# A change to a kernel

A Trainium2 kernel in raw Bass. Each change is traced through the code before it is run; then its result is given, and at the end why.

## The inputs

From the reference program:

~~~python
D_MODEL = 2048
BATCH = 1
SEQ = 256
DEPTH = 1
ATTN_HEADS = 8
ATTN_HEAD_DIM = 128
ATTN_WIDTH = ATTN_HEADS * ATTN_HEAD_DIM
DILATED_PATTERNS = ((128, 1), (512, 4), (2048, 16))
Q_BLOCK = 128
ROPE_THETA = 500000.0
ROT_DIM = ATTN_HEAD_DIM // 4
HGRN_HEADS = 8
HGRN_EXPAND = 128
HGRN_HEAD_V = 128
HGRN_KEY_WIDTH = HGRN_HEADS * HGRN_EXPAND
HGRN_VAL_WIDTH = HGRN_HEADS * HGRN_HEAD_V
HGRN_CHUNK = 64
MIX_WIDTH = ATTN_WIDTH + HGRN_VAL_WIDTH
IN_WIDTH = 3 * ATTN_WIDTH + 2 * HGRN_KEY_WIDTH + 2 * HGRN_VAL_WIDTH
D_FF = 5632
CONV_WIDTH = 3
N_MOD = 6
EPS = 1e-6
kernel_name = "hybrid_dilated_swa_hgrn2_convffn_adaln"
_drawn_inputs = setup_inputs
def setup_inputs(seed: int = 0) -> dict:
    key = jax.random.key(seed)
    ks = jax.random.split(key, 16)
    f32 = jnp.float32
    nrm = lambda k, shape, s: jax.random.normal(k, shape, f32) * s
    x = jax.random.normal(ks[0], (BATCH, SEQ, D_MODEL), f32)
    c = jax.random.normal(ks[1], (BATCH, D_MODEL), f32)
    offset = jax.random.randint(ks[2], (BATCH, 1), 0, 1024, dtype=jnp.int32)
    positions = offset + jnp.arange(SEQ, dtype=jnp.int32)[None, :]
    return {
        "x": x,
        "c": c,
        "positions": positions,
        "w_ada": nrm(ks[3], (DEPTH, D_MODEL, N_MOD * D_MODEL), 0.5 * D_MODEL ** -0.5),
        "b_ada": nrm(ks[4], (DEPTH, N_MOD * D_MODEL), 0.01),
        "norm1_w": 1.0 + nrm(ks[5], (DEPTH, D_MODEL), 0.02),
        "w_in": nrm(ks[6], (DEPTH, D_MODEL, IN_WIDTH), D_MODEL ** -0.5),
        "lb_logits": nrm(ks[7], (DEPTH + 1, HGRN_KEY_WIDTH), 0.5),
        "gnorm_w": 1.0 + nrm(ks[8], (DEPTH, HGRN_HEAD_V), 0.02),
        "w_out": nrm(ks[9], (DEPTH, MIX_WIDTH, D_MODEL), MIX_WIDTH ** -0.5),
        "norm2_w": 1.0 + nrm(ks[10], (DEPTH, D_MODEL), 0.02),
        "w_up": nrm(ks[11], (DEPTH, D_MODEL, 2 * D_FF), D_MODEL ** -0.5),
        "conv_w": nrm(ks[12], (DEPTH, CONV_WIDTH, 2 * D_FF), CONV_WIDTH ** -0.5),
        "conv_b": nrm(ks[13], (DEPTH, 2 * D_FF), 0.01),
        "w_down": nrm(ks[14], (DEPTH, D_FF, D_MODEL), D_FF ** -0.5),
        "final_norm_w": 1.0 + nrm(ks[15], (D_MODEL,), 0.02),
    }
def setup_inputs(seed=0):
    import zlib
    import numpy as np
    out = dict(_drawn_inputs(seed))
    spreads = {}
    factors = {'b_ada': 5.189,
     'norm1_w': 8.0,
     'lb_logits': 7.013,
     'gnorm_w': 8.0,
     'norm2_w': 8.0,
     'conv_b': 39.506,
     'final_norm_w': 7.547}
    for name, (base, spread) in spreads.items():
        noise = np.random.default_rng([zlib.crc32(name.encode()), seed]).standard_normal(out[name].shape)
        drawn = base * np.exp(spread * noise) if base else spread * noise
        out[name] = __import__('jax').numpy.asarray(drawn.astype(out[name].dtype))
    for name, factor in factors.items():
        out[name] = (out[name] * factor).astype(out[name].dtype)
    return out
~~~

## The kernel

This version passes the check below. Parts that the changes do not touch are left out, as marked.

~~~python
from contextlib import ExitStack
import numpy as np
import concourse.bass as bass
from concourse import mybir
F32 = mybir.dt.float32
F32R = mybir.dt.float32r
U8 = mybir.dt.uint8
I32 = mybir.dt.int32
ALU = mybir.AluOpType
ACT = mybir.ActivationFunctionType
AX = mybir.AxisListType
P = 128
SEQ, D, FF = 256, 2048, 5632
KT = D // P
TB = SEQ // P
# ... lines 16 to 21 stand in the diff
UW = 512
UK = 2
RING = 4
AHEAD = RING
AW = D // 2
HQ, HF, HG, AQ, AK = 0, 8, 16, 24, 32
# ... lines 28 to 30 left out
COLUMN = {"aq": 0, "ak": 1024, "av": 2048, "hq": 3072, "hf": 4096, "hi": 5120, "hg": 6144}
SLOT = {"aq": AQ, "ak": AK, "hq": HQ, "hf": HF}
# ... lines 33 to 35 left out
EARLY = 3
CHUNK = (4, 4, 4, 2, 2)
# ... lines 38 to 42 left out
BANK = [(2, 0, 4)[n] if n < EARLY else n % 2 * 2 for n in range(NG)]
def unit_of(u):
    if u < EARLY_UNITS:
        m = max(m for m in range(CHUNKS) if U0[m] <= u)
        pairs = CHUNK[m] // UK
# ... lines 48 to 59 left out
HGRN_AT = [8 * (3 + hd) for hd in range(HEADS)]
ATT_AT = (71, 81, 90, 91, 98, 100, 106, 107)
ATT_S = (7, 7, 5, 7, 5, 7, 5, 7)
ATT_O = (7, 7, 4, 6, 4, 6, 4, 6)
ATT_BUF = (0, 0, 1, 0, 1, 0, 1, 0)
ROPE_OF = (("aq", 0), ("ak", 0), ("aq", 1), ("ak", 1))
ROPES = tuple(8 * GROUP[key] + 8 for key in ROPE_OF)
OUT_PAIRS = (0, 1, 2, 4, 5, 3, 6, 7)
# ... lines 68 to 70 left out
    at = [EARLY_UNITS - 4 + k for k in range(4)]
# ... lines 72 to 83 left out
GATE_OF = (2, 3, 0, 1)
# ... lines 85 to 108 left out
class Steps:
    def __init__(self, eng, sem):
        self.eng, self.sem, self.n, self.base = eng, sem, 0, 0
    def do(self, ins):
        ins.then_inc(self.sem, 1)
        self.n += 1
    def wait(self, but=0):
        self.eng.wait_ge(self.sem, self.base + self.n - but)
    def then(self, ins):
        self.do(ins)
        self.wait()
# ... lines 120 to 122 left out
        assert self.n == self.per, (self.n, self.per)
        self.base, self.n = 0, self.start + times * self.per
def constants():
# ... lines 126 to 139 stand in the diff
    x_tok = x.rearrange("o (b p) d -> p (o b) d", p=P)
    out_tok = out.rearrange("o (b p) d -> p (o b) d", p=P)
    x1_dram = nc.dram_tensor("x1_spill", (P, TB, D), F32, kind="Internal").ap()
    with ExitStack() as ctx:
        def at(off, name, shape, dt=F32):
            return nc.alloc_sbuf_tensor_at(name, [P] + shape, dt, offset=BASE + off)
        def sem(name):
            return ctx.enter_context(nc.semaphore(name))
        BASE = 16512
        K = 1024
        wraw = at(0, "wraw", [RING, UK, UW])
# ... lines 151 to 155 left out
        xr = at(64 * K, "xr", [TB, D])
        g2b = at(80 * K, "g2b", [D])
        fnb = at(88 * K, "fnb", [D])
        Z = 96 * K
        pc = at(Z, "pc", [PC_RING, 2, CT * P])
        junk = at(Z + 48 * K, "junk", [D])
        x0 = at(Z + 56 * K, "x0", [TB, D])
        rows = at(Z + 73 * K + 512, "rows", [5, P])
        diag0 = at(Z + 88 * K + 512, "diag0", [TB, P])
        acc_c = at(Z + 94 * K, "acc_c", [2, 2, CT * P])
        htmp0 = at(Z + 48 * K, "htmp0", [4, SEQ])
# ... lines 167 to 179 stand in the diff
        turn0 = at(Z + 88 * K + 512, "turn0", [SEQ])
        turn1 = at(Z + 89 * K + 512, "turn1", [SEQ])
        rtmp = at(Z + 90 * K + 512, "rtmp", [2, SEQ])
        osq = at(Z + 92 * K + 512, "osq", [TB, DH])
# ... lines 184 to 189 left out
        x1 = at(Z + 40 * K, "x1", [TB, D])
        ytmp = at(Z + 69 * K, "ytmp", [UW])
# ... lines 192 to 203 left out
        junk2 = at(Z + 88 * K, "junk2", [UW])
        xsq = at(Z + 96 * K, "xsq", [UW])
        Q = Z + 104 * K
# ... lines 207 to 213 stand in the diff
        small = at(Q + K + 4 * NPRM + 28, "small", [256])
# ... lines 215 to 221 stand in the diff
        csilu = small[:, 0:16]
        A1, B1, A2, B2 = (small[:, 16 + 16 * j:32 + 16 * j] for j in range(4))
        lb, one_lb, lbm = small[:, 80:88], small[:, 88:96], small[:, 96:104]
        lbe = small[:, 104:120]
        ss, rstd = small[:, 120:122], small[:, 122:124]
# ... lines 227 to 238 left out
        bank = ctx.enter_context(nc.psum_tensor("bank", [P, 8, 512], F32))
        ps = [bank[:, b, :] for b in range(8)]
        col2 = [ps[SUM_BANK[hh]][:, 400 + 8 * hh:408 + 8 * hh] for hh in range(6)]
        s_in = sem("s_in")
# ... lines 243 to 246 left out
        s_lvm = sem("s_lvm")
# ... lines 248 to 253 left out
        s_diag0 = sem("s_diag0")
# ... lines 255 to 260 left out
        s_ev = sem("s_ev")
# ... lines 262 to 272 left out
        s_v = sem("s_v")
# ... lines 274 to 290 left out
        s_sw = sem("s_sw")
        s_turned = sem("s_turned")
        s_rope = sem("s_rope")
# ... lines 294 to 301 stand in the diff
        s_mB = sem("s_mB")
        s_cross = sem("s_cross")
        s_crossC = sem("s_crossC")
        s_o = sem("s_o")
        s_oc = sem("s_oc")
# ... lines 307 to 345 left out
        def ev(n):
            return 2 * n + 2
        first_of = [0]
        for l in range(LEVELS - 1):
# ... lines 350 to 358 stand in the diff
            def load_first(i):
                if i >= PC_RING:
                    if i - PC_RING in PC_OF_PE:
# ... lines 362 to 365 left out
                src = w_ada[row:row + P, 0:2 * D].rearrange("p (m n) -> p m n", m=2)[:, :, CH0[m] * P:CH0[m + 1] * P]
                sp.dma_start(pc[:, i % PC_RING, :, 0:CHUNK[m] * P], src).then_inc(s_pc[i % PC_RING], 16)
            def load(v, src):
                if v >= RING:
                    sp.wait_ge(s_lo, v - RING + 1)
                sp.dma_start(wraw[:, v % RING], src.rearrange("(k p) n -> p k n", p=P)).then_inc(s_w[v % RING], 16)
# ... lines 372 to 379 left out
            def load_in(v):
                n, j = unit_of(v)
                name, g = GROUPS[n]
                col = COLUMN[name] + g * UW
                load(v, w_in[j * UK * P:(j + 1) * UK * P, col:col + UW])
            sp.dma_start(rows[0:16, 0, :], c.rearrange("o (r p) -> (o r) p", p=P)).then_inc(s_c, 16)
            sp.dma_start(ident[:], tab_f32[:, 0:P]).then_inc(s_c, 16)
# ... lines 387 to 402 left out
            for v in range(U0[-2] + RING, UP0):
# ... lines 404 to 408 left out
                else:
                    pair, col = OUT_PAIRS[v % 8], (v - OUT0) // 8 * UW
                    load(v, w_out[pair * UK * P:(pair + 1) * UK * P, col:col + UW])
            def load_unit(w, unit, slot, k0, col):
                sp.wait_ge(s_lo, unit + (1 - RING))
                src = w[k0:k0 + UK * P, bass.ds(col, UW)].rearrange("(k p) n -> p k n", p=P)
                sp.dma_start(wraw[:, slot], src).then_inc(s_w[slot], 16)
            def load_ada(number, slot, mod, row, half):
                sp.wait_ge(s_ada, number + 1)
                src = w_ada[bass.ds(row, P), mod * D + half * AW:mod * D + (half + 1) * AW]
                sp.dma_start(araw[:, slot], src).then_inc(s_a[slot], 16)
            ph = UP
            def pairs(first, last, ada):
                with sp.Fori(first, last) as i:
                    for half in range(2):
                        for j in range(8):
                            load_unit(w_up, i * 16 + (ph.unit0 + half * 8 + j), j % RING, j * UK * P, i * UW + half * FF)
                            if ada and j % 4 == 1:
                                n = half * 2 + j // 4
                                load_ada(i * 4 + (ph.ada0 + n), n, G2, i * (2 * P) + n // 2 * P, n % 2)
# ... lines 429 to 441 left out
        def _(gp):
# ... lines 443 to 445 left out
            def init_acc(a, mod, done):
                st.then(gp.memset(a, 0.0))
                gp.dma_start(a[0:1, :], b_ada[:, mod * D:(mod + 1) * D]).then_inc(done, 16)
            def init_half(hh):
# ... lines 450 to 452 left out
                gp.dma_start(a[0:1, :], b_ada[:, mod * D + half * AW:mod * D + (half + 1) * AW]).then_inc(s_acch[half], 16)
            gp.dma_start(tab[:], tab_f32[:, P:]).then_inc(s_tab, 16)
            gp.dma_start(rtmp[:, 0, :].bitcast(I32), positions.to_broadcast([P, SEQ])).then_inc(s_tab, 16)
            gp.memset(epsq, EPS * DH).then_inc(s_cst, 1)
            gp.memset(amat[:], 0.0).then_inc(s_cst, 1)
            gp.memset(tot[:], 1.0).then_inc(s_cst, 1)
            def gather(r):
                name, g = ROPE_OF[r]
                half = ROT // 2
                gp.wait_ge(s_ev, ev(GROUP[name, g]))
                if r:
                    gp.wait_ge(s_rope, 64 * r)
                for e in range(4):
                    head, row = proj[:, SLOT[name] + 4 * g + e, :], e * ROT
                    gp.dma_start(turn0[row:row + ROT], head[0:ROT]).then_inc(s_sw, 16)
                    gp.dma_start(turn1[row:row + half], head[half:ROT]).then_inc(s_sw, 16)
                    gp.dma_start(turn1[row + half:row + ROT], head[0:half]).then_inc(s_sw, 16)
            def scatter(r):
                name, g = ROPE_OF[r]
                gp.wait_ge(s_turned, r + 1)
                for e in range(4):
                    gp.dma_start(proj[0:ROT, SLOT[name] + 4 * g + e, :], turn0[e * ROT:(e + 1) * ROT]).then_inc(s_rope, 16)
            for s in range(UP0):
                if s == LATER - RING:
# ... lines 477 to 488 stand in the diff
                            gp.wait_ge(s_gate, 2 * (hh - 2))
                        else:
                            gp.wait_ge(s_col, COLUMN_HALVES.index(hh - 2) + 1)
                        init_half(hh)
                for r in range(4):
                    if s == ROPES[r]:
                        gather(r)
                    elif s == ROPES[r] + 3:
                        scatter(r)
                if s == 115:
                    gp.wait_ge(s_ao, HEADS)
                    gp.dma_start(x1[:], x_tok).then_inc(s_xre, 16)
                if s == SUM_AT[5] + 3:
                    gp.wait_ge(s_col, len(COLUMN_HALVES))
                    init_acc(acc_g2[:], G2, s_accg)
            gp.wait_ge(s_h, 2 * KT)
            gp.dma_start(x1_dram, x1[:]).then_inc(s_spill, 16)
            gp.wait_ge(s_spill, 16)
            gp.wait_ge(s_pe, DOWN.pe0)
            gp.dma_start(xr[:], x1_dram).then_inc(s_xr, 16)
            gp.dma_start(fnb[:], final_norm_w.rearrange("(o d) -> o d", o=1).to_broadcast([P, D])).then_inc(s_xr, 16)
        @block.scalar
        def _(act):
            st = Steps(act, s_s)
            r0 = 16
            for src in (norm1_w.rearrange("o (r p) -> (o r) p", p=P),
# ... lines 515 to 517 left out
                act.dma_start(rows[r0:r0 + n, 0, :], src).then_inc(s_inc, 16)
# ... lines 519 to 542 left out
            def chunk_hi(n):
                act.wait_ge(s_redc, n + 1)
                for k in range(CH0[n], CH0[n + 1]):
                    if k >= 4:
                        act.wait_ge(s_h, k - 3)
                    act.activation(htmp0[:, k % 4], xT[:, k, :], ACT.Identity, bias=B1[:, k:k + 1], scale=A1[:, k:k + 1]).then_inc(s_ht, 1)
                    act.activation(h[:, k, 0, :], xT[:, k, :], ACT.Identity, bias=B1[:, k:k + 1], scale=A1[:, k:k + 1]).then_inc(s_hhi, 1)
# ... lines 550 to 557 left out
            def evacuate(n):
                name, g = GROUPS[n]
                act.wait_ge(s_pe, EVAC_AT[n] + 1)
                for q in range(2):
                    src = ps[BANK[n] + q]
                    if name in ("hi", "av"):
                        col = (name == "av") * HEADS * DH + g * UW
                        act.activation(vtok[:, q, col:col + UW], src, ACT.Copy).then_inc(s_ev, 1)
                    elif name == "hg":
                        act.activation(gtok[:, q, g * UW:(g + 1) * UW], src, ACT.Silu).then_inc(s_ev, 1)
                    else:
                        first = SLOT[name] + 4 * g + 2 * q
                        func = {"hq": ACT.Silu, "hf": ACT.Sigmoid, "aq": ACT.Copy, "ak": ACT.Copy}[name]
                        act.activation(proj[:, first:first + 2, :], src.rearrange("p (a t) -> p a t", a=2), func).then_inc(s_ev, 1)
            def x1_squares(g, b):
# ... lines 573 to 575 left out
                act.activation(x1sq[:], x1[:, b, g * UW:(g + 1) * UW], ACT.Square, accum_out=ssg[:, b, g:g + 1]).then_inc(s_x1sq, 1)
            def x1_columns(g):
                for q in range(2):
# ... lines 579 to 584 stand in the diff
                    hi_part(v % RING, (v // RING + 1) * 16, s + 1)
                for n in range(NG):
                    if s == EVAC_AT[n]:
# ... lines 588 to 591 left out
                    act.activation(cosr[:], cosr[:], ACT.Sin).then_inc(s_cs, 1)
                for hd in range(HEADS):
                    s0 = HGRN_AT[hd]
# ... lines 595 to 620 stand in the diff
                        for b in range(TB):
                            st.do(act.activation(osq[:, b], ps[6][:, b * P:(b + 1) * P], ACT.Square,
                                                 accum_out=oss[:, 2 * hd + b:2 * hd + b + 1]))
                        act.wait_ge(s_scA, hd + 1)
                        act.activation(proj[:, HQ + hd, :], ps[6][:, 0:SEQ], ACT.Copy).then_inc(s_oc, 1)
                if s == HGRN_AT[HEADS - 1] + 17:
                    st.wait()
                    act.activation(ord_, oss, ACT.Sqrt, bias=epsq, scale=1.0 / DH).then_inc(s_ort, 1)
                for a in range(HEADS):
                    buf, s0 = ATT_BUF[a], ATT_AT[a]
                    before = [e for e in range(a) if ATT_BUF[e] == buf]
# ... lines 632 to 639 left out
                    elif s == s0 + 4:
                        act.wait_ge(s_rden, a + 1)
                        act.activation(prob[buf][:, 0:P], prob[buf][:, 0:P], ACT.Copy, scale=rden[buf][:, 0:1]).then_inc(s_pn, 1)
                        act.activation(prob[buf][:, P:], prob[buf][:, P:], ACT.Copy, scale=rden[buf][:, 1:2]).then_inc(s_pn, 1)
                    elif s == s0 + 6:
# ... lines 645 to 647 left out
                        act.activation(probT[buf][:], ps[ATT_S[a]][:, 0:3 * P], ACT.Copy).then_inc(s_pTc, 1)
# ... lines 649 to 684 left out
            def ffn_half(i, half, finished, first=0):
                pe0 = (i * 2 + half) * ph.pe_per + ph.pe0
                banks = bank[:, 4 - 4 * half:8 - 4 * half, 256:512]
# ... lines 688 to 747 left out
        def _(pe):
# ... lines 749 to 752 left out
            def first_piece(i):
# ... lines 754 to 758 left out
                for k in range(2 * CHUNK[c]):
                    part, tile = k // CHUNK[c], k % CHUNK[c]
# ... lines 761 to 764 left out
            def chunk_columns(c):
                pe.wait_ge(s_pcd, sum(i < (c + 1) * KT for i in PC_OF_DVE))
                for k in range(2 * CHUNK[c]):
                    part, tile = k // CHUNK[c], k % CHUNK[c]
# ... lines 769 to 801 left out
            def token_unit(bank0, j, slot, hi, lo, tiles, early=None):
                for b in range(TB):
                    out, tok = ps[bank0 + b], slice(b * P, (b + 1) * P)
                    for k in range(UK):
                        kk = tiles + k
                        first, end = j == 0 and k == 0, j == 7 and k == UK - 1
                        pe.matmul(out, hi(kk, tok), whi[:, slot, k, :], start=first, stop=False)
                        pe.matmul(out, hi(kk, tok), wlo[:, slot, k, :], start=False, stop=False)
                        last = pe.matmul(out, lo(kk, tok), whi[:, slot, k, :], start=False, stop=end)
                    if early and b == 0:
                        last.then_inc(early, 1)
# ... lines 813 to 843 stand in the diff
                pe.wait_ge(s_mB, hd + 1)
                pe.wait_ge(s_mC, 6 * hd + 6)
                pe.wait_ge(s_crossC, hd + 1)
                pe.matmul(ps[6][:, 0:P], amat[:, 0:P], vtok[:, 0, cols], start=True, stop=True)
                pe.matmul(ps[6][:, P:SEQ], amat[:, 2 * P:], vtok[:, 0, cols], start=True, stop=False)
                pe.matmul(ps[6][:, P:SEQ], amat[:, P:2 * P], vtok[:, 1, cols], start=False, stop=True).then_inc(s_o, 1)
            def hgrn_transposes(half, banks):
                pe.wait_ge(s_y, 8 * half + 8)
# ... lines 852 to 859 stand in the diff
                q_h, k_h = proj[:, AQ + a, :], proj[:, AK + a, :]
                out = ps[ATT_S[a]]
                pe.wait_ge(s_ev, ev(GROUP["ak", a // 4]))
# ... lines 863 to 865 left out
                elif a == 2:
                    pe.wait_ge(s_mB, HEADS)
                    pe.wait_ge(s_mC, 6 * HEADS)
                elif a in (1, 3):
# ... lines 870 to 872 left out
                pe.matmul(out[:, 0:P], q_h[:, 0:P], k_h[:, 0:P], start=True, stop=True)
                pe.matmul(out[:, P:3 * P], q_h[:, P:SEQ], k_h, start=True, stop=True).then_inc(s_S, 1)
# ... lines 875 to 881 stand in the diff
                out, pT = ps[ATT_O[a]], probT[ATT_BUF[a]]
                pe.wait_ge(s_ev, ev(GROUP["av", a // 4]))
# ... lines 884 to 886 left out
                elif a > 3:
# ... lines 888 to 893 left out
            def column_sums(hh):
# ... lines 895 to 901 left out
                for k in range(8):
                    col = hh % 2 * AW + k * P
                    last = pe.matmul(col2[hh][:, k:k + 1], acc[:, col:col + P], ones[:, 0:1], start=True, stop=True)
                last.then_inc(s_col, 1)
            def gate_rows(e):
# ... lines 907 to 911 left out
                elif e == 2:
                    pe.wait_ge(s_mB, HEADS)
                    pe.wait_ge(s_mC, 6 * HEADS)
                else:
                    pe.wait_ge(s_oc, HEADS)
                col = GATE_OF[e] * UW
                pe.matmul(ps[GATE_BANK[e]], ones[:], acc[:, col:col + UW], start=True, stop=True).then_inc(s_gate, 1)
# ... lines 919 to 921 left out
            def x1_transposes(g):
# ... lines 923 to 928 left out
                for b in range(TB):
# ... lines 930 to 933 left out
                    for k in range(4):
                        col = k % 2 * SEQ + b * P
                        ins = pe.transpose(ps[4 + 2 * (g % 2) + k // 2][:, col:col + P],
                                           x1[:, b, (4 * g + k) * P:(4 * g + k + 1) * P], ident[:])
# ... lines 938 to 944 stand in the diff
            def after(s):
                if s == EARLY_UNITS + 4:
# ... lines 947 to 950 left out
                for hd in range(HEADS):
                    if s == HGRN_AT[hd] + 3:
                        scores_a(hd)
                    elif s == HGRN_AT[hd] + 7:
                        scores_b(hd)
# ... lines 956 to 1029 left out
            def channel_group(ph, i, h_done, bank0=0, reuse=4, j0=0):
# ... lines 1031 to 1051 left out
                for j in range(j0, ph.units, 2):
                    both = (j, j + 1) if j + 1 < ph.units else (j,)
# ... lines 1054 to 1081 left out
            def down_group(ph, i, hi, lo, unit0, bank0, reuse, ready, tail=False):
                for j in range(ph.units - (RING if tail else 0)):
# ... lines 1084 to 1086 left out
                    for b in range(TB):
                        if j == 0:
                            pe.wait_ge(s_evac, i * 2 + (ph.tile0 + b - reuse + 1 + 4))
                        for k in range(UK):
                            kk = j * UK + k
                            first, end = kk == 0, kk == ph.units * UK - 1
# ... lines 1093 to 1108 left out
            for b in range(TB):
                for j in range(ph.units - RING, ph.units):
                    slot = (ph.unit0 + 3 * ph.units + j) % RING
                    pe.wait_ge(s_lo, ph.unit0 + 3 * ph.units + j + 1)
                    for k in range(UK):
                        kk, tok = j * UK + k, slice(b * P, (b + 1) * P)
# ... lines 1115 to 1119 left out
        def _(dve):
# ... lines 1121 to 1135 left out
            def bound():
                dve.wait_ge(s_lbe, 1)
                st.then(dve.tensor_tensor(lbm, lbe[:, 0:8], lbe[:, 8:16], ALU.add))
                st.then(dve.reciprocal(lbm, lbm))
                st.then(dve.tensor_tensor(lb, lbe[:, 0:8], lbm, ALU.mult))
                dve.tensor_scalar(one_lb, lb, -1.0, 1.0, ALU.mult, ALU.add).then_inc(s_lb, 1)
            def angles():
                posf, ang, turns, wrap = rtmp[:, 0, :], sinr[:], cosr[:], rtmp[:, 1, :]
                MAGIC = 1.5 * 2 ** 23
                T1 = 6.28125
# ... lines 1146 to 1152 stand in the diff
                for part in (T1, T2, T3):
                    st.then(dve.scalar_tensor_tensor(out=ang, in0=turns, scalar=-part, in1=ang, op0=ALU.mult, op1=ALU.add))
                PI = float(np.float32(3.1415925))
                st.then(dve.tensor_scalar(ang, ang, PI, -PI, ALU.min, ALU.max))
                st.then(dve.tensor_scalar(turns, ang, np.pi / 2, None, ALU.add))
                st.then(dve.tensor_scalar(wrap, turns, PI, -2 * np.pi, ALU.is_gt, ALU.mult))
                st.then(dve.tensor_tensor(turns, turns, wrap, ALU.add))
# ... lines 1160 to 1164 left out
            def first_piece(i):
# ... lines 1166 to 1168 left out
                if r == 0:
                    if c >= 2:
                        dve.wait_ge(s_red, c - 1)
                    ins = dve.tensor_scalar(a, new, csilu[:, r:r + 1], None, ALU.mult)
                else:
                    dve.wait_ge(s_pcd, PC_OF_DVE.index(i))
                    ins = dve.scalar_tensor_tensor(out=a, in0=new, scalar=csilu[:, r:r + 1], in1=a, op0=ALU.mult, op1=ALU.add)
                ins.then_inc(s_pcd, 1)
            def chunk(c):
# ... lines 1178 to 1181 left out
                dve.tensor_tensor(A1[:, cols], acol[:, 0:n], n1w[:, cols], ALU.mult).then_inc(s_redc, 1)
# ... lines 1183 to 1193 left out
            for r in range(KT):
                if r not in PE_TILES[0]:
                    first_piece(r)
                if r == 1:
                    parameters()
                elif r == 3:
# ... lines 1200 to 1206 stand in the diff
                    first_lo(0)
                    first_lo(1)
            dve.wait_ge(s_xTc, KT // 2)
# ... lines 1210 to 1226 left out
            def piece(p):
# ... lines 1228 to 1233 left out
                dve.scalar_tensor_tensor(out=a, in0=araw[:, p % RING], scalar=csilu[:, r:r + 1], in1=a,
                                         op0=ALU.mult, op1=ALU.add).then_inc(s_ada, 1)
            def second_norm(hh):
                dve.wait_ge(s_col, COLUMN_HALVES.index(hh) + 1)
                mod, half = HALVES[hh]
                cols = slice(half * 8, half * 8 + 8)
                if mod == SH2:
                    dve.tensor_copy(B2[:, cols], col2[hh]).then_inc(s_colr, 1)
                else:
                    dve.scalar_tensor_tensor(out=A2[:, cols], in0=col2[hh], scalar=1.0, in1=n2w[:, cols],
                                             op0=ALU.add, op1=ALU.mult).then_inc(s_colr, 1)
# ... lines 1245 to 1270 stand in the diff
                dve.wait_ge((s_scA, s_scB)[part], hd + 1)
                if part == 0:
# ... lines 1273 to 1284 stand in the diff
            def turn(r):
                dve.wait_ge(s_cs, 2)
                dve.wait_ge(s_sw, 192 * (r + 1))
                st.do(dve.tensor_tensor(turn0[:], turn0[:], cosr[:], ALU.mult))
                st.then(dve.tensor_tensor(turn1[:], turn1[:], sinr[:], ALU.mult))
                dve.tensor_tensor(turn0[:], turn0[:], turn1[:], ALU.add).then_inc(s_turned, 1)
            def softmax_max(a):
                buf = ATT_BUF[a]
                m, sm = mx[buf], smask[buf]
                dve.wait_ge(s_S, a + 1)
                st.then(dve.tensor_tensor(sm[:], ps[ATT_S[a]][:, 0:3 * P], lnm, ALU.add))
                st.do(dve.tensor_reduce(m[:, 0:1], sm[:, 0:P], AX.X, ALU.max))
                st.then(dve.tensor_reduce(m[:, 1:2], sm[:, P:], AX.X, ALU.max))
                dve.tensor_scalar(m, m, -SCALE, None, ALU.mult).then_inc(s_smax, 1)
# ... lines 1299 to 1306 left out
            def hgrn_gated(half):
                dve.wait_ge(s_ev, ev(GROUP["hg", half]))
                for hd in range(4 * half, 4 * half + 4):
                    for b in range(TB):
                        g = gtok[:, b, hd * DH:(hd + 1) * DH]
                        dve.scalar_tensor_tensor(out=g, in0=proj[:, HQ + hd, b * P:(b + 1) * P],
                                                 scalar=ord_[:, 2 * hd + b:2 * hd + b + 1], in1=g,
                                                 op0=ALU.mult, op1=ALU.mult).then_inc(s_y, 1)
# ... lines 1315 to 1420 left out
            def conv_step(i, half, step):
# ... lines 1422 to 1437 left out
                elif step == 3:
                    st.wait()
                    for f in range(4):
                        ins = dve.scalar_tensor_tensor(out=dst[:, f, 2:], in0=evt[:, f, :SEQ - 2], scalar=w(0, f),
# ... lines 1442 to 1499 left out
            for g in range(ph_down.groups):
                pe0 = ph_down.pe0 + g * ph_down.pe_per
                for j in range(AHEAD, ph_down.units + AHEAD):
# ... lines 1503 to 1512 left out
                    if g == 0 and AHEAD + 13 <= j < AHEAD + 17:
                        q = j - AHEAD - 13
                        dve.wait_ge(s_red, CHUNKS + 1)
                        ins = dve.tensor_copy(g2b[:, q * UW:(q + 1) * UW], ps[4 + q])
# ... lines 1517 to 1543 left out
def kernel(**inputs):
# ... lines 1545 to 1550 left out
    f32, lv = constants()
    for name, a in [(n, _np.ascontiguousarray(inputs[n])) for n in _INS] + [("tab_f32", f32), ("tab_lv", lv)]:
        arrays[f"in_{name}"] = a
        args.append(nc.dram_tensor(f"in_{name}", a.shape, _mybir.dt.from_np(a.dtype), kind="ExternalInput").ap())
    args.append(nc.dram_tensor("out_0", (1, SEQ, D), _mybir.dt.float32, kind="ExternalOutput").ap())
# ... lines 1556 to 1558 left out
~~~

## The check

Each version is built for the chip and then run in the instruction-level simulator with its race detector on. The run must end, and the outputs must be finite and agree with the reference within bounds. A version can fail by a data race, a semaphore race, a deadlock, NaN or inf, wrong values, a read of memory that it has not written, or a refusal by the build. The simulator fills memory that was never written with NaN and refuses most reads of bytes that still belong to an earlier tile.

## Change 1, to the kernel above

~~~diff
--- before.py
+++ after.py
@@ -16,6 +16,7 @@
 HEADS, DH = 8, 128
 ROT = DH // 4
 LEVELS = 8
+MASKED = 6
 NF = FF // P
 EPS = 1e-6
 SCALE = DH ** -0.5
@@ -126,14 +127,18 @@
     t, s = np.arange(P)[:, None], np.arange(P)[None, :]
     def mult(d):
         return ((d >= 0) & (d <= 128)).astype(int) + ((d >= 0) & (d % 4 == 0)) + ((d >= 0) & (d % 16 == 0))
-    m = np.concatenate([mult(t - s), mult(t - s + P), mult(t - s)], 1).astype(np.float32)
+    m = np.concatenate([mult(t - s), mult(t - s + P)[::-1], mult(t - s)[::-1, ::-1]], 1).astype(np.float32)
     lnm = np.where(m > 0, np.log(np.maximum(m, 1)) / SCALE, -1e30).astype(np.float32)
     inv = (1.0 / (np.float32(500000.0) ** (np.arange(0, ROT, 2, dtype=np.float32) / np.float32(ROT)))).astype(np.float32)
     freq = np.tile(np.concatenate([-inv, inv]), P // ROT)[:, None]
     f32 = np.concatenate([np.eye(P, dtype=np.float32), lnm, freq], 1)
     s, t = np.arange(P)[:, None], np.arange(P)[None, :]
-    lv = [(s == t)] + [((s >> (l + 1)) == (t >> (l + 1))) & ((s >> l) % 2 == 0) & ((t >> l) % 2 == 1) for l in range(LEVELS - 1)]
-    return f32, np.stack(lv, 1).reshape(P, LEVELS * P).astype(np.float32)
+    lv = [np.stack([s == t, s == t], 1)]
+    for l in range(MASKED - 1):
+        near = (s >> (l + 1)) == (t >> (l + 1))
+        first = near & ((s >> l) % 2 == 0) & ((t >> l) % 2 == 1)
+        lv.append(np.stack([first, first.T], 1))
+    return f32, np.stack(lv, 1).reshape(P, MASKED * TB * P).astype(np.uint8)
 def build(nc, x, c, positions, w_ada, b_ada, norm1_w, w_in, lb_logits, gnorm_w, w_out,
           norm2_w, w_up, conv_w, conv_b, w_down, final_norm_w, tab_f32, tab_lv, out):
     w_in, w_out, w_up, w_down, w_ada = (w.rearrange("o k n -> (o k) n") for w in (w_in, w_out, w_up, w_down, w_ada))
@@ -167,13 +172,14 @@
         proj = at(Z, "proj", [40, SEQ])
         gtok = at(Z + 16 * K, "gtok", [TB, HEADS * DH])
         vtok = at(Z + 40 * K, "vtok", [TB, 2 * HEADS * DH])
-        qk = at(Z + 56 * K, "qk", [LEVELS, 2, SEQ])
+        qk = at(Z + 56 * K, "qk", [LEVELS, TB, 2, P])
+        k0 = at(Z + 82 * K, "k0", [P])
         amat = at(Z + 72 * K, "amat", [3 * P])
         smask = [at(Z + 73 * K + 512, "smask", [3 * P]), at(Z + 64 * K, "smask1", [3 * P])]
         prob = [at(Z + 75 * K, "prob", [3 * P]), at(Z + 65 * K + 512, "prob1", [3 * P])]
         probT = [at(Z + 76 * K + 512, "probT", [3 * P]), at(Z + 67 * K, "probT1", [3 * P])]
         tot = at(Z + 78 * K, "tot", [1024])
-        lvm = at(Z + 82 * K, "lvm", [LEVELS, P], U8)
+        lvm = at(Z + 102 * K, "lvm", [MASKED, TB, P], U8)
         tab = at(Z + 83 * K, "tab", [3 * P + 1])
         cosr = at(Z + 86 * K + 512, "cosr", [SEQ])
         sinr = at(Z + 87 * K + 512, "sinr", [SEQ])
@@ -207,7 +213,6 @@
         ident = at(Q, "ident", [P])
         ones = at(Q + 512, "ones", [P])
         evt = at(Z + 111 * K + 864 - 4 * K, "evt", [4, SEQ])
-        lvl = at(Z + 111 * K + 864 - 4 * K, "lvl", [LEVELS, P])
         g1b_later = at(Z + 111 * K + 864 - 4 * K, "g1b_later", [AW])
         NPRM = 65 + 4 * 88
         prm = at(Q + K, "prm", [NPRM])
@@ -215,7 +220,6 @@
         assert Q + K + 4 * NPRM + 28 + 256 * 4 <= Z + 107 * K + 864 and BASE + Z + 111 * K + 864 <= 229368
         g1q = [g1b[:, 0:UW], g1b[:, UW:], g1b_later[:, 0:UW], g1b_later[:, UW:]]
         lnm, freq = tab[:, 0:3 * P], tab[:, 3 * P:3 * P + 1]
-        qp, ks = qk[:, :, 0], qk[:, :, 1]
         n1w, n2w, lbl = prm[:, 16:32], prm[:, 32:48], prm[:, 48:64]
         gn = prm[:, 64:65]
         cw, cb = prm[:, 65:65 + 264], prm[:, 65 + 264:65 + 352]
@@ -294,8 +298,8 @@
         s_tot = sem("s_tot")
         s_ks = sem("s_ks")
         s_mC = sem("s_mC")
-        s_lvA = sem("s_lvA")
-        s_lvB = sem("s_lvB")
+        s_lv = sem("s_lv")
+        s_km = sem("s_km")
         s_scA = sem("s_scA")
         s_scB = sem("s_scB")
         s_mA = sem("s_mA")
@@ -350,9 +354,29 @@
             first_of.append(first_of[-1] + 4 * (P >> l))
         def factors(l):
             return tot[:, first_of[l]:first_of[l + 1]]
+        def factors_by_block(l):
+            return factors(l).rearrange("p (b x) -> p b x", b=TB)
         def decays(l):
             n = P >> l
-            return tot[:, first_of[l] + 1:first_of[l] + 4 * n - 1].rearrange("p (c x) -> p c x", c=2)[:, :, ::2].rearrange("p c n -> p n c")
+            inner = factors_by_block(l)[:, :, 1:2 * n - 1].rearrange("p b (c x) -> p b c x", c=2)
+            return inner[:, :, :, ::2].rearrange("p b c n -> p b n c")
+        def q_of(level, b):
+            return qk[:, level, b, b]
+        def k_of(level, b):
+            return qk[:, level, b, 1 - b]
+        def of_both(level, first, second):
+            w = 1 << level
+            return bass.AP(first.tensor, first.offset,
+                           [list(first.ap[0]), [2 * w, P // (2 * w)], [second.offset - first.offset + w, 2], [1, w]])
+        def second_halves(a, level):
+            return a.rearrange("p (n c w) -> p n c w", c=2, w=1 << level)[:, :, 1]
+        def k_both(level):
+            return k_of(level, 0) if level else k0[:]
+        def q_both(level):
+            return of_both(level, q_of(level, 1), q_of(level, 0))
+        def level_out(i):
+            col = P * (i + 1)
+            return ps[4 + col // UW][:, col % UW:col % UW + P]
         block = ctx.enter_context(nc.Block())
         @block.sync
         def _(sp):
@@ -477,12 +501,10 @@
                     gp.wait_ge(s_redc, CHUNKS)
                     init_half(0)
                     init_half(1)
-                    gp.dma_start(lvl[:].rearrange("p l t -> p (l t)"), tab_lv).then_inc(s_in, 16)
+                    gp.dma_start(lvm[:].rearrange("p l b t -> p (l b t)"), tab_lv).then_inc(s_lvm, 16)
                     for t in range(3):
                         gp.dma_start(rows[0:88, 1 + t, :], conv_w[0, t].rearrange("(r p) -> r p", p=P)).then_inc(s_in, 16)
                     gp.dma_start(rows[0:88, 4, :], conv_b.rearrange("o (r p) -> (o r) p", p=P)).then_inc(s_in, 16)
-                    gp.wait_ge(s_in, 5 * 16)
-                    gp.tensor_copy(lvm[:], lvl[:]).then_inc(s_lvm, 1)
                 for hh in range(2, 6):
                     if s == SUM_AT[hh - 2] + 2:
                         if HALVES[hh - 2][0] == G1:
@@ -579,6 +601,14 @@
                     act.wait_ge(s_x1T, 2 * g + q + 1)
                     act.activation(x1T[:, 4 * g + 2 * q:4 * g + 2 * q + 2, :],
                                    ps[4 + 2 * (g % 2) + q].rearrange("p (a t) -> p a t", a=2), ACT.Copy).then_inc(s_x1Tc, 1)
+            def merge_keys(hd, levels):
+                for l in levels:
+                    act.wait_ge(s_lv, (LEVELS - 1) * hd + l + 1)
+                    if l:
+                        act.activation(second_halves(k_of(l, 0), l), second_halves(k_of(l, 1), l), ACT.Copy).then_inc(s_km, 1)
+                    else:
+                        act.activation(k0[:].rearrange("p (n c w) -> p n c w", c=2, w=1), of_both(0, k_of(0, 0), k_of(0, 1)),
+                                       ACT.Copy).then_inc(s_km, 1)
             for s in range(LATER - AHEAD, UP0):
                 v = s + AHEAD
                 if s < UP0 - 1:
@@ -595,26 +625,31 @@
                     if s == s0 - 1:
                         act.wait_ge(s_ev, ev(GROUP["hf", hd // 4]))
                         if hd:
-                            act.wait_ge(s_lvA, hd)
+                            act.wait_ge(s_lv, (LEVELS - 1) * (hd - 1) + 2)
                         else:
                             act.wait_ge(s_lb, 1)
                         sig = proj[:, HF + hd, :]
-                        act.activation(decays(0), sig.rearrange("p (n c) -> p n c", c=2), ACT.Identity,
+                        act.activation(decays(0), sig.rearrange("p (b n c) -> p b n c", b=TB, c=2), ACT.Identity,
                                        bias=lb[:, hd:hd + 1], scale=one_lb[:, hd:hd + 1]).then_inc(s_tot, 1)
                     if s == s0:
                         act.wait_ge(s_tot, hd + 1)
                         if hd:
                             act.wait_ge(s_cross, hd)
-                        act.activation(ks[:, 0].rearrange("p (n c) -> p n c", c=2), decays(0), ACT.Identity,
+                        act.activation(qk[:, 0].rearrange("p b a (n c) -> p (b a) n c", c=2)[:, 1:3], decays(0), ACT.Identity,
                                        bias=ones[:, 0:1], scale=-1.0).then_inc(s_ks, 1)
+                    elif s == s0 + 2:
+                        merge_keys(hd, range(2))
+                    elif s == s0 + 4:
+                        merge_keys(hd, range(2, LEVELS - 1))
                     elif s == s0 + 9:
                         act.wait_ge(s_mB, hd + 1)
+                        act.wait_ge(s_cross, hd + 1)
                         for b in range(TB):
-                            for r0, w, col in ((0, 32, 0), (64, 32, 0), (0, 64, 1)):
-                                src = ps[5][r0:r0 + w, (2 * col + b) * P + r0 + w:(2 * col + b) * P + r0 + 2 * w]
-                                act.activation(amat[r0:r0 + w, b * P + r0 + w:b * P + r0 + 2 * w], src, ACT.Copy).then_inc(s_mC, 1)
-                        act.wait_ge(s_cross, hd + 1)
-                        act.activation(amat[:, 2 * P:], ps[6][:, 0:P], ACT.Copy).then_inc(s_crossC, 1)
+                            for first, w, i in ((0, 32, 6), (64, 32, 6), (0, 64, 7)):
+                                r0, c0 = first + b * w, first + (1 - b) * w
+                                act.activation(amat[r0:r0 + w, b * P + c0:b * P + c0 + w], level_out(i)[r0:r0 + w, c0:c0 + w],
+                                               ACT.Copy).then_inc(s_mC, 1)
+                        act.activation(amat[:, 2 * P:], ps[6][:, 3 * P:], ACT.Copy).then_inc(s_crossC, 1)
                     elif s == s0 + 11:
                         act.wait_ge(s_o, hd + 1)
                         st.wait()
@@ -813,31 +848,26 @@
                 last.then_inc(s_pe, 1)
             def scores_a(hd):
                 pe.wait_ge(s_ks, hd + 1)
-                pe.wait_ge(s_lvA, hd + 1)
+                pe.wait_ge(s_km, (LEVELS - 1) * hd + 2)
+                if hd:
+                    pe.wait_ge(s_mA, hd)
+                else:
+                    pe.wait_ge(s_ev, ev(EARLY - 1))
+                for b in range(TB):
+                    pe.matmul(ps[4][:, b * P:(b + 1) * P], k_of(0, b), proj[:, HQ + hd, b * P:(b + 1) * P], start=True, stop=True)
+                for l in range(2):
+                    last = pe.matmul(level_out(l + 1), k_both(l), q_both(l), start=True, stop=True)
+                last.then_inc(s_scA, 1)
+            def scores_b(hd):
+                pe.wait_ge(s_km, (LEVELS - 1) * (hd + 1))
                 if hd:
                     pe.wait_ge(s_mB, hd)
                     pe.wait_ge(s_mC, 6 * hd)
-                else:
-                    pe.wait_ge(s_ev, ev(EARLY - 1))
-                for i in range(4):
-                    for b in range(TB):
-                        tok = slice(b * P, (b + 1) * P)
-                        q = qp[:, i - 1, tok] if i else proj[:, HQ + hd, tok]
-                        col = (i % 2 * 2 + b) * P
-                        last = pe.matmul(ps[4 + i // 2][:, col:col + P], ks[:, max(i - 1, 0), tok], q, start=True, stop=True)
-                last.then_inc(s_scA, 1)
-            def scores_b(hd):
-                pe.wait_ge(s_lvB, hd + 1)
-                pe.wait_ge(s_mA, hd + 1)
-                if hd:
                     pe.wait_ge(s_oc, hd)
-                for i in range(4):
-                    for b in range(TB):
-                        tok = slice(b * P, (b + 1) * P)
-                        col = (i % 2 * 2 + b) * P
-                        last = pe.matmul(ps[4 + i // 2][:, col:col + P], ks[:, 3 + i, tok], qp[:, 3 + i, tok], start=True, stop=True)
+                for l in range(2, LEVELS - 1):
+                    last = pe.matmul(level_out(l + 1), k_both(l), q_both(l), start=True, stop=True)
                 last.then_inc(s_scB, 1)
-                pe.matmul(ps[6][:, 0:P], ks[:, 7, 0:P], qp[:, 7, P:SEQ], start=True, stop=True).then_inc(s_cross, 1)
+                pe.matmul(ps[6][:, 3 * P:], k_of(LEVELS - 1, 0), q_of(LEVELS - 1, 1), start=True, stop=True).then_inc(s_cross, 1)
             def hgrn_out(hd):
                 cols = slice(hd * DH, (hd + 1) * DH)
                 pe.wait_ge(s_ev, ev(GROUP["hi", hd // 4]))
@@ -852,8 +882,8 @@
                 for hd in range(4):
                     for b in range(TB):
                         col = (4 * half + hd) * DH
-                        last = pe.transpose(ps[banks[hd // 2]][:, hd % 2 * SEQ + b * P:hd % 2 * SEQ + (b + 1) * P],
-                                            gtok[:, b, col:col + DH], ident[:])
+                        out = ps[banks[hd // 2]][:, hd % 2 * SEQ + b * P:hd % 2 * SEQ + (b + 1) * P]
+                        last = pe.transpose(out[:, ::-1] if b else out, gtok[:, b, col:col + DH], ident[:])
                     if hd % 2:
                         last.then_inc(s_yT, 1)
             def attn_scores(a):
@@ -875,7 +905,8 @@
             def attn_transposes(a):
                 pe.wait_ge(s_pn, 2 * a + 2)
                 for t in range(3):
-                    last = pe.transpose(ps[ATT_S[a]][:, t * P:(t + 1) * P], prob[ATT_BUF[a]][:, t * P:(t + 1) * P], ident[:])
+                    out = ps[ATT_S[a]][:, t * P:(t + 1) * P]
+                    last = pe.transpose(out[:, ::-1] if t else out, prob[ATT_BUF[a]][:, t * P:(t + 1) * P], ident[:])
                 last.then_inc(s_pT, 1)
             def attn_out(a):
                 cols = slice((HEADS + a) * DH, (HEADS + a + 1) * DH)
@@ -938,7 +969,7 @@
                         if b and k % 2:
                             ins.then_inc(s_x1T, 1)
             def conv_columns():
-                pe.wait_ge(s_in, 5 * 16)
+                pe.wait_ge(s_in, 4 * 16)
                 for t in range(4):
                     last = pe.transpose(ps[7][:, 88 * t:88 * (t + 1)], rows[0:88, 1 + t, :], ident[0:88, 0:88])
                 last.then_inc(s_prmT, 1)
@@ -1146,7 +1177,8 @@
                 T2 = float(np.float32(np.round((2 * np.pi - T1) * 2 ** 20) / 2 ** 20))
                 T3 = 2 * np.pi - T1 - T2
                 dve.wait_ge(s_tab, 2 * 16)
-                st.then(dve.tensor_copy(wrap, posf.bitcast(I32)))
+                st.do(dve.tensor_copy(wrap[:, 0:P], posf.bitcast(I32)[:, 0:P]))
+                st.then(dve.tensor_copy(wrap[:, P:], posf.bitcast(I32)[:, SEQ - 1:P - 1:-1]))
                 st.then(dve.tensor_scalar(ang, wrap, freq, None, ALU.mult))
                 st.then(dve.tensor_scalar(turns, ang, 1.0 / (2 * np.pi), MAGIC, ALU.mult, ALU.add))
                 st.then(dve.tensor_scalar(turns, turns, -MAGIC, None, ALU.add))
@@ -1200,7 +1232,7 @@
                     dve.wait_ge(s_rt, 1)
                     st.then(dve.reciprocal(ss, rstd))
                     for b in range(TB):
-                        dve.tensor_scalar(diag0[:, b], ident[:], ss[:, b:b + 1], None, ALU.mult).then_inc(s_diag0, 1)
+                        dve.tensor_scalar(diag0[:, b], ident[:, ::-1] if b else ident[:], ss[:, b:b + 1], None, ALU.mult).then_inc(s_diag0, 1)
                 elif r == 7:
                     angles()
                 elif r == 15:
@@ -1245,26 +1277,23 @@
             def level(hd, l):
                 w, n = 1 << l, P >> l
                 if l < LEVELS - 2:
-                    first, second = (factors(l)[:, e:e + 2 * n:2].rearrange("p (n c) -> p n c", c=2) for e in (1, 2 * n))
+                    first, second = (factors_by_block(l)[:, :, e:e + n:2].rearrange("p b (n c) -> p b n c", c=2) for e in (1, n))
                     st.do(dve.tensor_tensor(decays(l + 1), first, second, ALU.mult))
-                both = (lambda a: a.rearrange("p a (m w) -> p (a m) w", w=w))
+                both = (lambda a: a.rearrange("p b a (m w) -> p (b a m) w", w=w))
                 ins = dve.tensor_tensor(both(qk[:, l + 1]), both(qk[:, l]), factors(l).unsqueeze(2).to_broadcast([P, 4 * n, w]),
                                         ALU.mult)
-                if l == 1:
-                    ins.then_inc(s_lvA, 1)
-                    dve.wait_ge(s_lvA, hd + 1)
+                ins.then_inc(s_lv, 1)
+                if l < LEVELS - 2:
+                    dve.wait_ge(s_lv, (LEVELS - 1) * hd + l + 1)
                     st.wait()
-                elif l == LEVELS - 2:
-                    ins.then_inc(s_lvB, 1)
-                else:
-                    st.then(ins)
             def first_level(hd):
-                pairs = (lambda a: a.rearrange("p (n c) -> p n c", c=2))
+                queries = qk[:, 0].rearrange("p b a (n c) -> p (b a) n c", c=2)[:, ::3]
                 dve.wait_ge(s_ev, ev(GROUP["hq", hd // 4]))
                 dve.wait_ge(s_tot, hd + 1)
                 if hd:
                     dve.wait_ge(s_cross, hd)
-                st.then(dve.tensor_tensor(pairs(qp[:, 0]), pairs(proj[:, HQ + hd, :]), decays(0), ALU.mult))
+                st.then(dve.tensor_tensor(queries, proj[:, HQ + hd, :].rearrange("p (b n c) -> p b n c", b=TB, c=2), decays(0),
+                                          ALU.mult))
                 dve.wait_ge(s_ks, hd + 1)
                 level(hd, 0)
             def collect(hd, part):
@@ -1273,12 +1302,15 @@
                     if hd:
                         dve.wait_ge(s_o, hd)
                     else:
-                        dve.wait_ge(s_lvm, 1)
-                for i in range(2 if part else 4):
-                    ins = dve.copy_predicated(amat[:, 0:2 * P].rearrange("p (b t) -> p b t", b=TB),
-                                              lvm[:, 4 * part + i, :].unsqueeze(1).to_broadcast([P, TB, P]),
-                                              ps[4 + i // 2][:, i % 2 * 2 * P:(i % 2 * 2 + 2) * P].rearrange("p (b t) -> p b t", b=TB))
-                    if i < (1 if part else 3):
+                        dve.wait_ge(s_lvm, 16)
+                levels = range(3, MASKED) if part else range(3)
+                for i in levels:
+                    if i:
+                        scores = level_out(i).unsqueeze(1).to_broadcast([P, TB, P])
+                    else:
+                        scores = ps[4][:, 0:SEQ].rearrange("p (b t) -> p b t", b=TB)
+                    ins = dve.copy_predicated(amat[:, 0:2 * P].rearrange("p (b t) -> p b t", b=TB), lvm[:, i], scores)
+                    if i < levels[-1]:
                         st.then(ins)
                     else:
                         ins.then_inc((s_mA, s_mB)[part], 1)
~~~

### Trace

1. Hunks in order.
- `MASKED = 6`.
- `constants`: `lnm` reversed for block 1; `tab_lv` uint8 [128, 1536].
- `qk` [8, 2, 2, 128]; `k0` at Z+82K; `lvm` to Z+102K.
- `lvl`, `qp`, `ks` removed.
- `s_lvA`, `s_lvB` become `s_lv`, `s_km`.
- Helpers `decays`, `q_of`, `k_of`, `of_both`, `level_out`.
- GpSimd: `lvm` by DMA on `s_lvm`; `s_in` wait and copy removed.
- `merge_keys` on ACT, at s0+2 and s0+4.
- ACT copies from banks 5, 6 into `amat`.
- `scores_a`, `scores_b`: new banks, new waits.
- Two transposes with reversed PSUM output.
- `s_in` wait 64.
- Reversed positions; reversed `ident` in `diag0`.
- `level`, `first_level`, `collect` rewritten.

2. Space. `qk` stays 8·512·4 = 16 KiB. `k0` takes 512 B of the old `lvm` KiB. `lvm` spans 102K to 103.5K, below Q = 104K; `acc_c` at 94K ends at 102K if `CT` is 4, the largest `CHUNK`. Other buffers near 102K would be in lines left out.

3. Table loads. Four DMAs remain on `s_in`, 64, matching `conv_columns`. One uint8 DMA writes all 1536 B of `lvm` and gives 16; `collect(0, 0)` waits 16. The removed GpSimd wait guarded the removed copy.

4. Does the `tot` layout fit a reversed block? Per level, offsets are q0 0, k0 128, k1 256, q1 384; `[:, 1:3]` gives the keys, `[:, ::3]` the queries. For l=0, n=128, a block has 256 factors: c=0 lands at 1, 3, …, 127, c=1 at 128, 130, …, 254. Block 0: odd queries take the even decay, even keys the odd decay. Block 1: odd keys (earlier in time) take the even decay (later), even queries the odd one (earlier). For l=5, n=4: `first` is entries 1, 3, `second` 4, 6, filling `decays(6)` [2, 1, 2]. The products match the recurrence.

5. Merged scores. For l ≥ 1 `merge_keys` puts block 1's odd segments into `k_of(l, 0)`; for l = 0 the merged keys go to `k0`. `q_both` takes even segments of q1 and, by step −384+w, odd segments of q0. Entry (s even, t odd) is block 0, mask `first`; (s odd, t even) is block 1, mask `first.T`. For i=6, b=1, first=64: rows 96:128, columns 64:96, odd keys against even queries. `s_mC` still gains 6 per head.

6. Reversal end to end. `diag0[p, 1, j]` is nonzero at j=127−p, so block 1 columns flip; the matmul that uses it is left out. `SEQ-1:P-1:-1` covers 255 to 128. Score block 2 has reversed query rows, block 3 reversed rows and columns, as in `m`. Transposes t=1, 2 restore query order; keys of t=2 stay reversed like `vtok[:, 1]`. `gtok` is restored likewise. On a negative step in an fp32 transpose output the Trainium skill does not say; refusal stays an open, unranked risk.

7. `merge_keys` order. Level l brings `s_lv` to 7hd+l+1: hd=0 gives 1…7, hd=3 22…28, hd=7 50…56. The ACT wait for 7hd+l+1 follows the DVE read of `qk[:, l]`, so the overwrite is safe. `k0` is written before `s_km` reaches 7hd+1; `scores_a` waits 7hd+2. Reuse of `k0` and `qk` by the next head sits behind `s_cross ≥ hd` on ACT and DVE. `decays(0)` is rewritten after `s_lv ≥ 7(hd−1)+2`, past level 0's reads. ACT now blocks at s0+4 until level 6; the DVE step of each level is left out, so a cycle can be neither shown nor excluded.

8. PSUM. `level_out`: i=1, 2 in bank 4 at 256, 384; i=3…6 fill bank 5; i=7 bank 6 at 0; the cross product bank 6 at 384. `scores_a` writes bank 4 after `s_mA ≥ hd`. `scores_b` writes bank 5 after `s_mB`, `s_mC`, bank 6 after `s_oc ≥ hd`; the earlier cross read is covered by `s_crossC` in `hgrn_out`. ACT reads bank 5 after `s_mB ≥ hd+1` and bank 6 after `s_cross ≥ hd+1`. `col2` lies in columns 400…448 of `SUM_BANK`, which is left out.

9. Removed wait: `pe.wait_ge(s_mA, hd + 1)` in `scores_b`. It guarded the banks, and it also carried an order on `amat`. Old chain: last copy of part 0 → `s_mA` → `scores_b` → `s_scB` → first copy of part 1. Does anything still order those two writes?
- hd=0, part 0: i=0, 1 end in `st.then(ins)`; i=2 writes `amat[:, 0:256]` and only does `ins.then_inc(s_mA, 1)`.
- Part 1: `dve.wait_ge(s_scB, 1)`; the `if part == 0:` waits are skipped; i=3 writes the same `amat[:, 0:256]` pattern.
- `s_scB` now derives from `s_km ≥ 7`, and for hd>0 from `s_mB`, `s_mC`, `s_oc` of the previous head. None derives from this head's `s_mA`.
- The sole printed wait on `s_mA` is in `scores_a(hd+1)`, at s0+11, after `scores_b(hd)` at s0+7. For hd=7 the value 8 has no printed waiter.
The Trainium skill, "VectorE: DVE Perf Modes", warns that the per-op drain is no visibility fence between two Vector instructions. Every other pair in this loop is separated by a semaphore wait. This pair has lost its own, on every head. The masks select disjoint elements, so values are unharmed, but the access patterns coincide.

10. Consequences of the same gap. `hgrn_out` reads `amat` after `s_mB`, `s_mC`, `s_crossC`, none tied to copy i=2. `gate_rows(2)` waits `s_mB ≥ 8`, and the last read of bank 4 now signals only `s_mA`. These hold only if a later Vector increment stands for an earlier instruction. What DVE runs between the two `collect` parts is left out; a self-wait there could restore the order, but no printed line does.

11. Weighing. Shapes, counts, masks and reversal agree (steps 3–8), so wrong values or NaN are not expected. The fault visible in the printed lines is the unordered pair of writes to `amat` in `collect`, first met at head 0 between i=2 and i=3. A refusal of the reversed PSUM output or a cycle at s0+4 would rest on unseen behaviour. A pass needs unseen DVE waits to cover step 9. The forecast is a data race.

Verdict before the run: it fails with a data race (chance of passing: 40 in 100).

### Result

The version passed the check. It also gave the right result on a Trainium2 chip.

## Why change 1 passed

A near version failed with a data race:

~~~text
PsumBankConflict: PSUM bank conflict (core 0): DVE READ(bank) and the earlier PE WRITE(bank) both use PSUM bank 5, partitions 0-31, and nothing orders them: the earlier instruction is PE instruction #862 and engine DVE is only synchronized with PE instructions through #811.
Prior Instruction I-4023 :  PE Matmult out=[dt.float32@bank_set+2944:[[4096, 128], [1, 128]]] in=[dt.float32@qk_68_set+2944:[[4096, 128], [64, 2], [-352, 2], [1, 32]], dt.float32@qk_68_set+2688:[[4096, 128], [1, 128]]] start_tensor_calc=True stop_tensor_calc=True tile_size=(128, 128) tile_position=(0, 0) 
[cut]
~~~

From that version to this one:

~~~diff
--- before.py
+++ after.py
@@ -639,7 +639,7 @@
                                        bias=ones[:, 0:1], scale=-1.0).then_inc(s_ks, 1)
                     elif s == s0 + 2:
-                        merge_keys(hd, range(3))
+                        merge_keys(hd, range(2))
                     elif s == s0 + 4:
-                        merge_keys(hd, range(3, LEVELS - 1))
+                        merge_keys(hd, range(2, LEVELS - 1))
                     elif s == s0 + 9:
                         act.wait_ge(s_mB, hd + 1)
@@ -849,5 +849,5 @@
             def scores_a(hd):
                 pe.wait_ge(s_ks, hd + 1)
-                pe.wait_ge(s_km, (LEVELS - 1) * hd + 3)
+                pe.wait_ge(s_km, (LEVELS - 1) * hd + 2)
                 if hd:
                     pe.wait_ge(s_mA, hd)
@@ -856,5 +856,5 @@
                 for b in range(TB):
                     pe.matmul(ps[4][:, b * P:(b + 1) * P], k_of(0, b), proj[:, HQ + hd, b * P:(b + 1) * P], start=True, stop=True)
-                for l in range(3):
+                for l in range(2):
                     last = pe.matmul(level_out(l + 1), k_both(l), q_both(l), start=True, stop=True)
                 last.then_inc(s_scA, 1)
@@ -864,6 +864,6 @@
                     pe.wait_ge(s_mB, hd)
                     pe.wait_ge(s_mC, 6 * hd)
-                    pe.wait_ge(s_crossC, hd)
-                for l in range(3, LEVELS - 1):
+                    pe.wait_ge(s_oc, hd)
+                for l in range(2, LEVELS - 1):
                     last = pe.matmul(level_out(l + 1), k_both(l), q_both(l), start=True, stop=True)
                 last.then_inc(s_scB, 1)
@@ -875,6 +875,4 @@
                 pe.wait_ge(s_mC, 6 * hd + 6)
                 pe.wait_ge(s_crossC, hd + 1)
-                if hd:
-                    pe.wait_ge(s_oc, hd)
                 pe.matmul(ps[6][:, 0:P], amat[:, 0:P], vtok[:, 0, cols], start=True, stop=True)
                 pe.matmul(ps[6][:, P:SEQ], amat[:, 2 * P:], vtok[:, 0, cols], start=True, stop=False)
@@ -1306,5 +1304,5 @@
                     else:
                         dve.wait_ge(s_lvm, 16)
-                levels = range(4, MASKED) if part else range(4)
+                levels = range(3, MASKED) if part else range(3)
                 for i in levels:
                     if i:
~~~

The weak point is the removed `pe.wait_ge(s_mA, hd + 1)` in `scores_b`: its matmuls may now overlap `collect(hd, 0)`. The Trainium skill, "PSUM — Partial Sum Buffer", gives the rule: two engines on one bank × quadrant collide even at disjoint columns.

The split of levels keeps them apart. With `for l in range(2)` and `range(3, MASKED) if part else range(3)`, `scores_a` and part 0 touch only bank 4: columns 0:256, then `level_out(1)` and `level_out(2)` at 256 and 384. `scores_b` writes only banks 5 and 6, after `s_mB`, `s_mC` and `s_oc` of the previous head. Bank 4 is reused after `pe.wait_ge(s_mA, hd)`.

The near version moved `level_out(3)`, bank 5 columns 0:128, into part 0. In its message, output offset 2944 = 5·512 + 384 is `level_out(6)`, and step −352 = −384 + 32 with key offset 2688 = 5·512 + 128 is l=5 of `scores_b`. The DVE read is not named; of the printed DVE reads of bank 5 only copy i=3 of part 0 fits. Of this head's matmuls it waits only on those that `s_scA` covers (its other wait is `s_o` of the previous head, or `s_lvm` at head 0), while the copies of part 1 wait on `s_scB`, which follows that matmul. Message and skill page agree.

The `amat` pair i=2, i=3 that the trace blamed stands in this passing version. Both are DVE writes under disjoint masks. What orders them for the detector is not shown: DVE waits left out.

The trace in hindsight. Step 9 went wrong: "This pair has lost its own, on every head." It assumed that no DVE wait in the lines left out stands between the two writes. The cited warning in the Trainium skill, "VectorE: DVE Perf Modes", measures a read after a write, not a write after a write. The step also conceded "values are unharmed", and step 10 conceded that the DVE work between the parts is left out; step 11 still ranked an open question as a visible fault.

Step 9 passed over the wait's cross-engine duty with "It guarded the banks". Step 8 already held the numbers that close it: part 0 reads bank 4 only, `scores_b` writes banks 5 and 6. That shows why the wait could go as far as the banks are concerned. Step 10's doubt about bank 4 and `s_mB ≥ 8` raised no report either. The counts in steps 2 to 8 hold on recount.

To carry over. When a wait between a PE writer and a DVE reader of PSUM is removed, compute the bank of every access on both sides and check that the unordered sets share no bank × quadrant. Do not forecast a race from two same-engine writes when the lines between them are left out: a wait there may order them.
